# A change to a kernel

A Trainium2 kernel in Tile. Each change is traced through the code before it is run; then its result is given, and at the end why.

## The inputs

From the reference program:

~~~python
D_MODEL = 2048
BATCH = 1
SEQ = 256
DEPTH = 2
MOBA_WIDTH = D_MODEL // 2
MOBA_HEAD_DIM = 64
MOBA_HEADS = MOBA_WIDTH // MOBA_HEAD_DIM
MOBA_BLOCK = 256
MOBA_TOPK = 3
MOBA_Q_CHUNK = 16
ROPE_THETA = 500000.0
ROPE_DIM = MOBA_HEAD_DIM // 4
GMLP_WIDTH = D_MODEL - MOBA_WIDTH
GMLP_CHUNK = 128
GMLP_GROUP_DIM = 128
GMLP_GROUPS = GMLP_WIDTH // GMLP_GROUP_DIM
GMLP_LN_EPS = 1e-5
EVEN_IN_WIDTH = 3 * MOBA_WIDTH + 2 * GMLP_WIDTH
RWKV_HEAD_DIM = 64
RWKV_HEADS = D_MODEL // RWKV_HEAD_DIM
DECAY_LORA = 96
AAA_LORA = 96
MV_LORA = 64
GATE_LORA = 256
RWKV_GN_EPS = 64e-5
D_FF = ((8 * D_MODEL // 3 + 255) // 256) * 256
CONV_WIDTH = 3
NORM_EPS = 1e-6
N_EVEN = (DEPTH + 1) // 2
N_ODD = DEPTH // 2
N_VRES = max(N_ODD - 1, 0)
kernel_name = 'hybrid_moba_gmlp_rwkv7_convffn'
_first_inputs = setup_inputs
_narrow_inputs = setup_inputs
~~~

The reference program's inputs, by name, type and shape:

~~~text
x: float32 [1, 256, 2048]
mix_norm_g: float32 [2, 2048]
ffn_norm_g: float32 [2, 2048]
final_norm_g: float32 [2048]
even_w_in: float32 [1, 2048, 5120]
even_w_out: float32 [1, 2048, 2048]
sgu_ln_g: float32 [1, 1024]
sgu_ln_b: float32 [1, 1024]
sgu_w: float32 [1, 8, 128, 128]
sgu_b: float32 [1, 8, 128]
rwkv_mu: float32 [1, 6, 2048]
rwkv_w_rkv: float32 [1, 3, 2048, 2048]
rwkv_w_o: float32 [1, 2048, 2048]
rwkv_w0: float32 [1, 2048]
rwkv_w1: float32 [1, 2048, 96]
rwkv_w2: float32 [1, 96, 2048]
rwkv_a0: float32 [1, 2048]
rwkv_a1: float32 [1, 2048, 96]
rwkv_a2: float32 [1, 96, 2048]
rwkv_g1: float32 [1, 2048, 256]
rwkv_g2: float32 [1, 256, 2048]
rwkv_k_k: float32 [1, 2048]
rwkv_k_a: float32 [1, 2048]
rwkv_r_k: float32 [1, 2048]
rwkv_gn_g: float32 [1, 2048]
rwkv_gn_b: float32 [1, 2048]
rwkv_v0: float32 [0, 2048]
rwkv_v1: float32 [0, 2048, 64]
rwkv_v2: float32 [0, 64, 2048]
ffn_w_up: float32 [2, 2048, 11264]
ffn_conv_w: float32 [2, 3, 5632]
ffn_conv_b: float32 [2, 5632]
ffn_w_down: float32 [2, 5632, 2048]
~~~

## The kernel

This version passes the check below. Parts that the changes do not touch are left out, as marked.

~~~python
import math
from contextlib import ExitStack
import numpy as np
import concourse.bass as bass
import concourse.tile as tile
from concourse import bass_utils, bacc, mybir
from concourse._compat import with_exitstack
F32 = mybir.dt.float32
F32R = mybir.dt.float32r
AF = mybir.ActivationFunctionType
ALU = mybir.AluOpType
AX = mybir.AxisListType
PSUM = bass.MemoryType.PSUM
P = 128
D = 2048
S = 256
KT = D // P
DFF = 5632
FT = DFF // P
NEG = -1.0e30
VEC = {}
def _vec_layout():
    off = 0
    for name, n in (("mix0", 16), ("ffn0", 16), ("mix1", 16), ("ffn1", 16), ("fin", 16),
                    ("mu", 96), ("w0", 16), ("a0", 16), ("kk", 16), ("ka", 16), ("rk", 16),
                    ("gnb", 16), ("cw0", 132), ("cb0", 44), ("cw1", 132), ("cb1", 44)):
        VEC[name] = off
        off += n
    return off
NVEC = _vec_layout()
CST = {"ident": 0, "cos": 128, "sin": 384, "amask": 640, "tril": 1024}
NCST = 1024 + 128
LEVELS = (2, 4, 8, 16)
CSR = {"aq": 0, "m1": 256, "eye": 288, "lev": 320, "par": 384, "sel": 386, "rst": 388}
NCSR = 388 + 4 * 65
DEC = math.exp(-0.5) / 2
KO = 12
BANKS = {"pd": 2, "pa": 1, "sc": 3}
class Trunk:
    def __init__(self, ctx, tc, a):
        self.ctx, self.tc, self.nc, self.a = ctx, tc, tc.nc, a
        nc = self.nc
        self.const = ctx.enter_context(tc.tile_pool(name="const", bufs=1))
        self.xpool = ctx.enter_context(tc.tile_pool(name="xpool", bufs=1))
        self.wpool = ctx.enter_context(tc.tile_pool(name="wpool", bufs=1))
        self.spool = ctx.enter_context(tc.tile_pool(name="spool", bufs=1))
        self.ps = ctx.enter_context(tc.tile_pool(name="ps", bufs=1, space=PSUM))
        self.turn = 0
        self.x2 = [self.xpool.tile([P, 2, S], F32, name=f"x{k}") for k in range(KT // 2)]
        self.x = [self.x2[k // 2][:, k % 2] for k in range(KT)]
        self.vec = self.const.tile([P, NVEC], F32, name="vec")
        nc.sync.dma_start(self.vec[:, 0:16], a["vec"][:, 0:16])
        self.ident = self.const.tile([P, 128], F32, name="ident")
        self.mean_col = self.const.tile([P, 1], F32, name="mean_col")
        nc.gpsimd.memset(self.mean_col, 1.0 / D)
        warm = self.spool.tile([P, 1], F32, name="warm")
        nc.scalar.activation(warm, self.mean_col, AF.Gelu)
        self.mhalf = self.const.tile([P, 16], F32, name="mhalf")
        nc.gpsimd.memset(self.mhalf, -0.5)
    def bank(self, tag):
        return self.ps.tile([P, 512], F32, name=tag, bufs=BANKS[tag])
    def twin(self):
        return self.ps.tile([P, 2, 512], F32, name="pp")
    def dense_bank(self):
        self.turn += 1
        if self.turn % 4 < 2:
            return self.bank("pd")
        if self.turn % 4 == 2:
            self.two = self.twin()
        return self.two[:, self.turn % 2]
    def v(self, name, i=0, n=1):
        o = VEC[name] + i
        return self.vec[:, o:o + n]
    def load_w(self, src, n, np_=P):
        nc = self.nc
        raw = self.wpool.tile([P, 1024], F32, name="w_raw", bufs=4)
        if isinstance(src, list):
            n *= len(src)
            for i, s in enumerate(src):
                nc.sync.dma_start(raw[:np_, i * s.shape[-1]:(i + 1) * s.shape[-1]], s)
        else:
            nc.sync.dma_start(raw[:np_, :n], src)
        hi = self.wpool.tile([P, 1024], F32R, name="w_hi", bufs=3)
        lo = self.wpool.tile([P, 1024], F32R, name="w_lo", bufs=3)
        halves = [(slice(None, np_), slice(j, min(j + 512, n))) for j in range(0, n, 512)]
        for h in halves:
            nc.scalar.copy(hi[h], raw[h])
        for h in halves:
            nc.vector.tensor_sub(lo[h], raw[h], hi[h])
        return hi, lo
    def feed(self, blocks, pieces):
        nc = self.nc
        for src in blocks:
            n = src.shape[-1]
            raw = self.wpool.tile([P, 1024], F32, name="w_raw", bufs=4)
            nc.sync.dma_start(raw[:, :n], src)
            hi = self.wpool.tile([P, 1024], F32R, name="w_hi", bufs=3)
            lo = self.wpool.tile([P, 1024], F32R, name="w_lo", bufs=3)
            self.fed.append((hi, lo))
            for j in range(0, n, 512):
                e = min(j + 512, n)
                nc.scalar.copy(hi[:, j:e], raw[:, j:e])
                yield
            for j in range(0, n, pieces):
                nc.vector.tensor_sub(lo[:, j:j + pieces], raw[:, j:j + pieces], hi[:, j:j + pieces])
                yield
    def dense_f(self, xc, o, sub=2, n=None):
        nc = self.nc
        n = n or len(xc)
        for k in range(n):
            if k % 8 == 0:
                kn = min(8, n - k)
                self.fneed += (kn + 3) // 4
            if k % sub == 0:
                self.fneed += 1
                while self.fdone < self.fneed + AHEAD and next(self.feeder, self) is not self:
                    self.fdone += 1
                if k % 8 == 0:
                    hi, lo = self.fed.pop(0)
            j = k % 8 * P
            h, l = hi[:, j:j + P], lo[:, j:j + P]
            if k < n - 1:
                nc.tensor.matmul(o, h, xc[k], start=k == 0, stop=False)
            nc.tensor.matmul(o[:, 0:S], l, xc[k][:, 0:S], start=False, stop=False)
            if k == n - 1:
                nc.tensor.matmul(o, h, xc[k], start=False, stop=True)
            if (k + 1) % sub == 0:
                yield
    def dense_ag(self, src, xc, ps, mw=P, sub=None, n=None):
        nc = self.nc
        n = n or len(xc)
        w = mw * len(ps)
        step = 1024 // w
        load = lambda k0: self.load_w(src[:, k0 * w:min(k0 + step, n) * w], (min(k0 + step, n) - k0) * w)
        nxt = load(0)
        for k0 in range(0, n, step):
            kn = min(step, n - k0)
            hi, lo = nxt
            for k in range(k0, k0 + kn):
                if k == k0 + kn - 1 and k0 + kn < n:
                    nxt = load(k0 + kn)
                for i, o in enumerate(ps):
# ... lines 143 to 153 left out
                    if k == n - 1:
                        nc.tensor.matmul(o, h, xc[k], start=False, stop=True)
                if sub and (k + 1) % sub == 0:
                    yield
    def dense_a(self, src, xc, mw=P, ms=1, two=True):
        ps = [self.dense_bank()[:mw, 0:S * (1 + two)] for _ in range(ms)]
        for _ in self.dense_ag(src, xc, ps, mw):
            pass
        return ps
    def fold(self, out, o):
        t = self.spool.tile([P, S], F32, name="half", bufs=2)[:o.shape[0]]
        self.nc.scalar.copy(t, o[:, S:2 * S])
        self.nc.vector.tensor_add(out, o[:, 0:S], t)
    def accumulate(self, m, o):
        for h in range(0, o.shape[-1], S):
            self.nc.vector.tensor_add(self.x[m], o[:, h:h + S], self.x[m])
    def dense_bg(self, src, xc, ps, pre=lambda k: None, one=0):
        nc = self.nc
        n = KT
        def load(k0):
            pre(k0)
            cut = 1 if k0 < one else 2
            return [self.load_w(src[:, k * 512:(k + cut) * 512], 512 * cut) for k in range(k0, k0 + 2, cut)]
        nxt = load(0)
        for k0 in range(0, n, 2):
            cut = 1 if k0 < one else 2
            ws = nxt
            for k in (k0, k0 + 1):
                if k == k0 and k0 + 2 < n:
                    nxt = load(k0 + 2)
                j = (k - k0) % cut * 512
# ... lines 185 to 192 left out
    def dense_b(self, src, xc, pre=lambda k: None, one=0):
        ps = [self.dense_bank() for _ in range(2)]
        for _ in self.dense_bg(src, xc, ps, pre, one):
            pass
        return ps
    def norm_begin(self, g, pool, tag):
        self.ng = g
        self.nacc = None
        self.nxc = []
        self.npool, self.ntag = pool, tag
    def norm_square(self, k):
        nc = self.nc
        sq = self.spool.tile([P, S], F32, name="sq", bufs=2)
        nc.scalar.activation(sq, self.x[k], AF.Square)
        if k == KT - 1:
            self.nlast = sq
        elif k == 0:
            self.nacc = self.spool.tile([P, S], F32, name="sqacc")
            nc.gpsimd.tensor_scalar_add(self.nacc, sq, KT * 1e-6)
        else:
            nc.gpsimd.tensor_add(self.nacc, self.nacc, sq)
    def norm_gain(self, k):
        nc = self.nc
        x, g = self.x[k], self.v(self.ng, k)
        if self.ng == "fin":
            if k % 2 == 0:
                self.nxc.append(self.npool.tile([P, 2, S], F32, name=self.ntag))
            nc.scalar.activation(self.nxc[-1][:, k % 2], x, AF.Identity, scale=g)
        elif self.npool is not None:
            t = self.npool.tile([P, 2 * S], F32R, name=self.ntag)
# ... lines 223 to 226 left out
    def norm_feed(self, k):
        self.norm_square(k)
        self.norm_gain(k)
    def rsqrt_cols(self, out, src, eps):
        t = self.spool.tile([P, 16], F32, name="rs_tmp", bufs=2)
        n = out.shape[-1]
        self.nc.gpsimd.tensor_scalar_add(t[:, :n], src, eps)
        self.nc.gpsimd.tensor_tensor(out, t[:, :n], self.mhalf[:, :n], op=ALU.pow)
    def norm_end(self):
        nc = self.nc
# ... lines 237 to 241 left out
        self.rcol = self.spool.tile([P, 2], F32, name="rcol", bufs=2)
        ms = self.spool.tile([P, 2], F32, name="ms", bufs=2)
        nc.vector.tensor_copy(ms, ps[:, 0:2])
        nc.gpsimd.tensor_tensor(self.rcol, ms, self.mhalf[:, 0:2], op=ALU.pow)
        self.rb = self.spool.tile([P, S], F32, name="rb", bufs=1)
        pb = self.bank("pa")
# ... lines 248 to 253 left out
    def split(self, t, src):
        nc = self.nc
        hi, lo = t[:, 0:S], t[:, S:2 * S]
        if len(src.shape) == 3:
            hi, lo = (z.rearrange("p (c t) -> p c t", c=2) for z in (hi, lo))
        nc.scalar.copy(hi, src)
        nc.vector.tensor_sub(lo, src, hi)
    def residual(self, w, xc, ms=1):
        for m in range(0, KT, ms):
            for i, o in enumerate(self.dense_a(w[m // ms], xc, ms=ms, two=len(xc) >= KT and m < KT - 1)):
                self.accumulate(m + i, o)
                self.norm_feed(m + i)
    def first(self, k):
        self.nc.sync.dma_start(self.x2[k // 2], self.a["xT"][k // 2])
        for i in (k, k + 1):
            self.norm_gain(i)
    def even(self, xcp, ypool, ytag):
        nc, a = self.nc, self.a
        yc = [ypool.tile([P, 2 * S], F32R, name=ytag) for _ in range(KT)]
        with self.tc.tile_pool(name="even", bufs=1) as ev:
            self.norm_begin("mix0", xcp, "xc")
            xc = self.nxc
            ps0 = self.dense_b(a["w_evb"][0], xc, self.first, 2)
            for k in range(KT):
                self.norm_square(k)
            nc.sync.dma_start(self.ident, a["cst"][:, 0:128])
            lnb = ev.tile([P, 3, 1024], F32, name="lnb")
            c2 = ev.tile([P, NCST - 128], F32, name="cst2")
            wsT = ev.tile([P, 8, P], F32, name="wsT")
            cc = lambda n, w: c2[:, CST[n] - 128:CST[n] - 128 + w]
            def gains(b):
                cs = slice(512 * b, 512 * b + 512)
                nc.sync.dma_start(lnb[:, 0:2, cs], a["sgu_vec"][:, 0:2, cs].to_broadcast([P, 2, 512]))
            gains(0)
            def consts(k):
                if k == 6:
                    gains(1)
                elif k == 8:
                    nc.sync.dma_start(lnb[:, 2], a["sgu_vec"][:, 2].to_broadcast([P, 1024]))
                elif k == 10:
                    nc.sync.dma_start(wsT, a["sgu_wT"])
                elif k == 12:
                    nc.sync.dma_start(c2, a["cst"][:, 128:NCST])
                elif k == 14:
                    nc.sync.dma_start(self.vec[:, 16:NVEC], a["vec"][:, 16:NVEC])
            self.norm_end()
            vn = ev.tile([P, 2, 1024], F32, name="vn")
            for b in range(2):
                ps = ps0 if b == 0 else self.dense_b(a["w_evb"][b], xc, consts)
                for t in range(2):
                    gv = ev.tile([P, 4, P], F32, name="gv", bufs=2)
                    nc.scalar.activation(gv.rearrange("p a b -> p (a b)"), ps[t], AF.Gelu,
                                         scale=self.rcol[:, t:t + 1])
                    st = ev.tile([P, 4, 6], F32, name="st", bufs=2)
                    mv = ev.tile([P, 4, 2], F32, name="mv", bufs=2)
                    rs = ev.tile([P, 4], F32, name="rs", bufs=2)
# ... lines 310 to 320 left out
            wm = ev.tile([P, 8, P], F32, name="wm")
            nc.vector.tensor_mul(wm, wsT, cc("tril", P).unsqueeze(1).to_broadcast([P, 8, P]))
            for g in range(8):
                o, = self.dense_a(a["w_eva"][g], xc)
                u = ev.tile([P, S], F32, name="u", bufs=2)
                self.fold(u, o)
                nc.gpsimd.tensor_mul(u, u, self.rb)
                nc.scalar.activation(u, u, AF.Gelu)
                pm = self.bank("pa")
# ... lines 330 to 332 left out
                mx = ev.tile([P, 2, P], F32, name="mx", bufs=2)
                nc.vector.tensor_add(mx, pm[:, 0:S].rearrange("p (c t) -> p c t", c=2),
                                     lnb[:, 2, g * P:(g + 1) * P].unsqueeze(1).to_broadcast([P, 2, P]))
                nc.vector.tensor_mul(u, u, mx.rearrange("p c t -> p (c t)"))
                self.split(yc[8 + g], u)
            vt = ev.tile([P, 2, 1024], F32, name="vt")
            for b in range(2):
# ... lines 340 to 343 left out
            w = dict(vt=vt, xc=xc, cc=cc, qs=[ev.tile([P, S], F32, name=f"qs{i}") for i in range(2)])
            for n in ("cos", "sin"):
                w[n] = ev.tile([P, S], F32, name=n)
                nc.gpsimd.tensor_mul(w[n], cc(n, S), self.rb)
            for p in range(10):
                heads = self.heads_in(p, ev, w) if p < 8 else iter(())
                lead(heads, RL)
                weave((self.heads_values(p - 2, ev, w, yc), 3) if p >= 2 else (iter(()), 1),
                      (self.heads_scores(p - 1, ev, w), 4) if 1 <= p < 9 else (iter(()), 1),
                      (heads, 18 - RL))
        return yc[8:] + yc[:8]
    def heads_in(self, p, ev, w):
        nc = self.nc
        q = ev.tile([P, 2, S], F32, name="qk", bufs=3)
        for i in range(2):
            o = self.dense_bank()
            for k, _ in enumerate(self.dense_ag(self.a["w_eva"][8 + 2 * p + i], w["xc"], [o], sub=2)):
                if i and k == 4:
                    nc.vector.tensor_add(q[:, 0], q[:, 0], w["qs"][0])
                yield
            raw = ev.tile([P, S], F32, name="qraw", bufs=2)
            self.fold(raw, o)
            u = ev.tile([P, S], F32, name="qu", bufs=2)
# ... lines 367 to 373 left out
    def heads_scores(self, p, ev, w):
# ... lines 375 to 386 left out
        for h in range(2):
            e = ev.tile([P, 384], F32, name="e", bufs=4)
# ... lines 389 to 392 left out
        for e in es:
            mx = ev.tile([P, 4], F32, name="smx", bufs=4)
# ... lines 395 to 403 left out
    def heads_values(self, p, ev, w, yc):
# ... lines 405 to 408 left out
        for n, (e, mx) in zip(("pa", "sc"), zip(*w.pop(p))):
            rc = ev.tile([P, 2], F32, name="src", bufs=2)
# ... lines 411 to 416 left out
            pT = ev.tile([P, 384], F32, name="pT", bufs=2)
# ... lines 418 to 425 left out
        yield
        self.split(yc[p], po[:, 0:S])
    def ffn(self, l):
        nc, a = self.nc, self.a
        xc, hc = self.nxc, []
        with self.tc.tile_pool(name=f"ffn{l}", bufs=1) as fp:
            for j in range(FT):
# ... lines 433 to 435 left out
                gt = fp.tile([P, 2 + S], F32, name="gt", bufs=2)
                nc.gpsimd.memset(gt[:, 0:2], 0.0)
                self.fold(gt[:, 2:2 + S], og)
                nc.gpsimd.tensor_mul(gt[:, 2:2 + S], gt[:, 2:2 + S], self.rb)
                cv = fp.tile([P, S], F32, name="cv", bufs=2)
                nc.vector.tensor_scalar(cv, gt[:, 0:S], self.v(f"cw{l}", j), self.v(f"cb{l}", j),
# ... lines 442 to 446 left out
                sg = fp.tile([P, S], F32, name="sg", bufs=2)
                nc.scalar.activation(sg, cv, AF.Silu)
                up = fp.tile([P, S], F32, name="up", bufs=2)
                self.fold(up, ou)
                nc.gpsimd.tensor_mul(up, up, self.rb)
                nc.gpsimd.tensor_mul(up, up, sg)
                t = fp.tile([P, 2 * S], F32R, name="hc", bufs=FT)
                self.split(t, up)
# ... lines 455 to 458 left out
    def final(self, out):
        nc = self.nc
        for k, t in enumerate(self.nxc):
            for h in ((0, 1), (1, 2)) if k == 0 else ((0, 2),):
                e, rb = (nc.gpsimd, self.rb) if k % 3 == 2 else (nc.vector, self.pb)
                v = t[:, h[0]:h[1]]
                e.tensor_mul(v, v, rb.unsqueeze(1).to_broadcast([P, h[1] - h[0], S]))
                nc.sync.dma_start(out[k, :, h[0]:h[1]], v)
    def rwkv(self, xcp):
        nc, a, tc = self.nc, self.a, self.tc
        with ExitStack() as es:
            rp = es.enter_context(tc.tile_pool(name="rw", bufs=1))
            mp = es.enter_context(tc.tile_pool(name="rwm", bufs=16))
            cr = rp.tile([P, NCSR], F32, name="csr")
            nc.scalar.dma_start(cr, a["csr"])
            self.cc = lambda n, w, o=0: cr[:, CSR[n] + o:CSR[n] + o + w]
            hv = rp.tile([P, 4, 16], F32, name="hv")
# ... lines 476 to 480 left out
            vt = rp.tile([P, 2, D], F32, name="vt")
            tl = [rp.tile([P, 2 * S], F32R, name=f"tl{i}") for i in range(2)]
            sg = [rp.tile([P, 2 * S], F32R, name=f"sg{i}") for i in range(2)]
            with tc.tile_pool(name="rwh", bufs=1) as hp:
                hd, xv = [], []
                om = hp.tile([P, 16], F32, name="om")
                nc.vector.tensor_scalar(om, self.v("mu", 48, 16), -1.0, 1.0, op0=ALU.mult, op1=ALU.add)
                def spread(t, m):
                    nc.scalar.copy(t[:, 0:S], m)
                    nc.vector.tensor_sub(t[:, S:2 * S], m, t[:, 0:S])
                for k in range(KT):
                    t = hp.tile([P, 2 * S + 1], F32, name=f"hd{k}")
                    nc.gpsimd.memset(t[:, 0:1], 0.0)
                    hd.append(t)
                def first():
                    for k in range(KT):
# ... lines 497 to 499 left out
                        m = hp.tile([P, S], F32, name="mix", bufs=3)
# ... lines 501 to 503 left out
                        t = xcp.tile([P, 2 * S], F32R, name="xc")
# ... lines 505 to 507 left out
                def mix(i, k, pool, tag, bufs):
                    d = hd[k]
                    if i == 1:
                        nc.vector.tensor_sub(d[:, S + 1:2 * S + 1], d[:, 0:S], d[:, 1:S + 1])
                    m = pool.tile([P, S], F32, name=tag, bufs=bufs)
                    nc.vector.scalar_tensor_tensor(m, d[:, S + 1:2 * S + 1], self.v("mu", 16 * i + k),
                                                   d[:, 1:S + 1], op0=ALU.mult, op1=ALU.add)
                    return m
                def mixes(i, out, pool, tag):
                    for k in range(KT):
                        t = pool.tile([P, 2 * S], F32R, name=tag)
                        spread(t, mix(i, k, hp, "mix", 3))
                        out.append(t)
                        yield
                def value(b):
                    ps = [self.dense_bank() for _ in range(2)]
                    yield from self.dense_bg(a["w_v1"][b], xv, ps)
                    for t in range(2):
                        nc.scalar.copy(vt[:, t, b * 512:(b + 1) * 512], ps[t])
                    yield
                def lora(i, src, mw, ms, post):
# ... lines 529 to 534 left out
                    for k in range(KT):
                        if k % step == 0:
                            n = min(step, KT - k) * w
                            raw = self.wpool.tile([P, 1024], F32, name="w_raw", bufs=4)
                            nc.sync.dma_start(raw[:, :n], src[:, k * w:k * w + n])
                        for j in ms_:
                            c = k % step * w + j * mw
                            nc.tensor.matmul(ps[j], raw[:, c:c + mw], xc[k], start=k == 0, stop=k == KT - 1)
                        if k % 4 == 3:
                            for q in range(k + LA - 3, min(k + LA + 1, KT)):
                                xc.append(mix(i, q, hp, "mv", LA))
                                yield
                    post(ps)
                    yield
                def post_w(ps):
                    m = hp.tile([P, S], F32, name="mix", bufs=3)
                    nc.scalar.activation(m[:96], ps[0], AF.Tanh)
                    self.split(tl[0][:96], m[:96])
                def post_a(ps):
                    self.split(tl[1][:96], ps[0])
                def post_g(ps):
                    for i, o in enumerate(ps):
                        m = hp.tile([P, S], F32, name="mix", bufs=3)
                        nc.scalar.activation(m, o, AF.Tanh, scale=0.5)
                        nc.vector.tensor_scalar(m, m, 0.5, 0.5, op0=ALU.mult, op1=ALU.add)
                        self.split(sg[i], m)
# ... lines 561 to 565 left out
                f = first()
                lead(f, 4)
                v0 = value(0)
                for k in range(8):
                    lead(f, 2)
                    lead(v0, 1)
                    if k >= 4:
                        lead(lw, 1)
                weave((v0, 1), (value(1), 9), (lw, 17 - 4), (take(mk, 8), 8))
                weave((value(2), 9), (la, 17), (mk, 8))
                v3 = value(3)
                lead(v3, 1)
                weave((v3, 8), (lg, 17), (mr, MR))
            w = dict(xk=xk, xr=xr, vt=vt, tl=tl, sg=sg)
            with tc.tile_pool(name="rws", bufs=1) as sp:
                yc = []
                def part(n, end=KO):
                    for p in range(len(yc), min(len(yc) + n, end)):
                        t = mp.tile([P, 2 * S], F32R, name="mx")
                        self.split(t, vt[:, :, p * P:(p + 1) * P])
                        yc.append(t)
                def early(m0, m1):
                    for m in range(m0, m1):
                        o = self.bank("pd")
                        yield from self.dense_f(yc, o)
                        self.accumulate(m, o)
                blocks = [a[n][m][:, j:min(j + 1024, w_)] for n, m_, w_ in (("w_kr", 32, D), ("w_o1", KT, KO * P))
                          for m in range(m_) for j in range(0, w_, 1024)]
                self.fed, self.fneed, self.fdone = [], 0, 0
                self.feeder = self.feed(blocks, 2 * P)
                for j in range(9):
                    chain = self.quad(j - 1, sp, w) if j else iter(())
                    tail = self.quad_tail(j - 2, sp, w) if j > 1 else iter(())
                    if j == 8:
                        part(KO)
                        chain = chained(chain, self.quad_tail(7, sp, w))
                        drive(chain, tail, early(0, KT), KT * KO // 2)
                    else:
                        drive(chain, tail, self.quad_in(j, sp, w, part if j == 7 else None), 34)
            part(KT, KT)
            self.norm_begin("ffn1", xcp, "xc")
            self.residual(a["w_o1b"], yc[KO:], 2)
    def mm3(self, o, wh, wl, t, start, stop):
        xh, xl = t[:, 0:S], t[:, S:2 * S]
        k = wh.shape[0]
        self.nc.tensor.matmul(o, wh, xh[:k], start=start, stop=False)
        self.nc.tensor.matmul(o, wh, xl[:k], start=False, stop=False)
        self.nc.tensor.matmul(o, wl, xh[:k], start=False, stop=stop)
    def quad_in(self, j, sp, w, part):
        nc, a, cc, hv = self.nc, self.a, self.cc, self.hv
        tt, act = nc.vector.tensor_tensor, nc.scalar.activation
        c4 = lambda t: t.rearrange("p (c t) -> p c t", c=4)
        flat = lambda t: t.rearrange("p c t -> p (c t)")
        d = dict(E=sp.tile([P, 2, 4, 65], F32, name="E"), Ei=sp.tile([P, 2, 4, 65], F32, name="Ei"),
                 fs=sp.tile([P, 2, 3], F32, name="fs", bufs=2), kk=sp.tile([P, 2, S], F32, name="kkt"),
                 kp=sp.tile([P, 2, S], F32, name="kp"), ta=sp.tile([P, 2, S], F32, name="ta"),
                 n8=sp.tile([P, 2, 2, 4], F32, name="n8", bufs=2), n4=sp.tile([P, 2, 4], F32, name="n4", bufs=2),
                 ar=sp.tile([P, 2, 2, 4, 64], F32, name="ar", bufs=2))
        for z in range(2):
            p = 2 * j + z
            pk = self.bank("pd")
            dk = self.dense_f(w["xk"], pk)
            wh, wl = self.load_w(a["w_l2"][p, :, 0:2 * P], 2 * P)
            yield from take(dk, 3 if z == 0 else 1)
            pz = self.bank("pa")
            for i in range(2):
                self.mm3(pz[:, i * S:(i + 1) * S], wh[:96, i * P:(i + 1) * P], wl[:96, i * P:(i + 1) * P],
                         w["tl"][i], True, True)
            th = sp.tile([P, 4, 65], F32, name="th")
            nc.gpsimd.memset(th[:, :, 0:1], 0.0)
            act(th[:, :, 1:65], c4(pz[:, 0:S]), AF.Tanh, scale=0.5, bias=hv[:, 0, p:p + 1])
            ta = d["ta"][:, z]
            act(ta, pz[:, S:2 * S], AF.Tanh, scale=0.5, bias=hv[:, 1, p:p + 1])
            yield from take(dk, 1)
            nc.vector.tensor_scalar_add(th[:, :, 1:65], th[:, :, 1:65], 1.0)
            cs = sp.tile([P, 4, 65], F32, name="cs")
            nc.vector.tensor_tensor_scan(flat(cs), cc("rst", 260), flat(th), 0.0, op0=ALU.mult, op1=ALU.add)
            yield from take(dk, 1)
            tt(th, cs, cs[:, :, 32:33].to_broadcast([P, 4, 65]), op=ALU.subtract)
            E, Ei = d["E"][:, z], d["Ei"][:, z]
            act(flat(E), flat(th), AF.Exp, scale=-DEC)
            act(flat(Ei), flat(th), AF.Exp, scale=DEC)
            yield from take(dk, 1)
            tt(d["fs"][:, z], E[:, 0:3, 64], Ei[:, 1:4, 0], op=ALU.mult)
            kp = d["kp"][:, z]
            nc.vector.tensor_scalar(kp, ta, hv[:, 2, p:p + 1], hv[:, 3, p:p + 1], op0=ALU.mult, op1=ALU.add)
            nc.vector.tensor_scalar(ta, ta, 0.5, 0.5, op0=ALU.mult, op1=ALU.add)
            nc.gpsimd.tensor_mul(c4(ta), c4(ta), Ei[:, :, 1:65])
            yield from dk
            pr = self.bank("pd")
            dr = self.dense_f(w["xr"], pr)
            yield from take(dr, 1)
            kk = d["kk"][:, z]
            sq = sp.tile([P, S], F32, name="ksq")
            kr = sp.tile([P, S], F32, name="kr", bufs=2)
            self.fold(kr, pk)
            act(kk, kr, AF.Copy, scale=self.v("kk", p))
            act(sq, kr, AF.Square, scale=self.v("kk", p))
            nc.gpsimd.tensor_mul(kp, kr, kp)
            for _ in dr:
                if part and z:
                    part(2)
                yield
            ge = lambda t: t.rearrange("p (g e) t -> p g e t", e=2)
            rr = sp.tile([P, S], F32, name="kr", bufs=2)
            self.fold(rr, pr)
            tt(d["ar"][:, z, :, 0::3], ge(c4(rr)), ge(E)[:, :, :, 1:65], op=ALU.mult)
            nc.vector.scalar_tensor_tensor(rr, rr, self.v("rk", p), kp, op0=ALU.mult, op1=ALU.mult)
            if z == 0:
                w["sums"] = lambda: self.sums((sq, rr), d, 0)
# ... lines 676 to 679 left out
            if z == 0:
                w["sums"]()
    def sums(self, ts, d, z):
        nc = self.nc
        pb = self.bank("sc")
        for i, t in enumerate(ts):
            for c in range(2):
                nc.tensor.transpose(pb[:, i * S + c * P:i * S + (c + 1) * P], t[:, c * P:(c + 1) * P], self.ident)
        nc.vector.tensor_reduce(d["n8"][:, z].rearrange("p i n -> p (i n)"),
                                pb.rearrange("p (n t) -> p n t", t=64), axis=AX.X, op=ALU.add)
        n4 = d["n4"][:, z]
        nc.gpsimd.tensor_scalar_max(n4, d["n8"][:, z, 0], 1e-24)
        nc.gpsimd.tensor_tensor(n4, n4, self.mhalf[:, 0:4], op=ALU.pow)
    def quad(self, j, sp, w):
        nc, a, cc, vt = self.nc, self.a, self.cc, w["vt"]
        mm, tt = nc.tensor.matmul, nc.vector.tensor_tensor
        Q = range(2)
        hs = [slice(0, 64), slice(64, 128)]
        qs = [slice(32 * q, 32 * q + 32) for q in range(4)]
        c2 = lambda t: t.rearrange("p (c t) -> p c t", c=2)
        flat = lambda t: t.rearrange("p a t -> p (a t)")
        d = w[j]
        ar4 = [d["ar"][:, z].rearrange("p g (e a) t -> p (g e) (a t)", e=2) for z in Q]
        bk = sp.tile([P, 4, 256], F32, name="bk", tag="bkuv")
        pn = self.bank("sc")
        for z in Q:
            for c in range(2):
                for h in range(2):
                    mm(pn[hs[h], z * S + c * P:z * S + (c + 1) * P],
                       d["n4"][:, z, 2 * c + h:2 * c + h + 1].to_broadcast([P, 64]), self.ident,
                       start=True, stop=True)
        kp4 = d["kp"].rearrange("p z (c e t) -> p (z c) e t", c=2, e=2)
        Ei4 = d["Ei"].rearrange("p z (c e) t -> p (z c) e t", e=2)
        for e in range(2):
            nc.gpsimd.tensor_mul(bk[:, :, 192 * e:192 * e + 64], kp4[:, :, e], Ei4[:, :, e, 1:65])
        yield 1
        k2 = flat(d["kk"])
        tt(k2, k2, pn, op=ALU.mult)
        tt(bk[:, :, 64:192], d["ta"].rearrange("p z (c t) -> p (z c) t", c=2),
           d["kk"].rearrange("p z (c t) -> p (z c) t", c=2), op=ALU.mult)
        tt(d["ar"].rearrange("p z g a t -> p (z g) a t")[:, :, 1:3],
           d["kk"].rearrange("p z (g e t) -> p (z g) e t", g=2, e=2),
           d["E"].rearrange("p z (g e) t -> p (z g) e t", e=2)[:, :, :, 0:64], op=ALU.mult)
        yield 2
        AQ = sp.tile([P, 8, 2, P], F32, name="AQ")
        bk4 = [bk[:, 2 * z:2 * z + 2].rearrange("p c (e n) -> p (c e) n", e=2) for z in Q]
        for z in Q:
            if z:
                pp = self.twin()
            pqs = [pp[:, h] if z else self.bank("sc") for h in range(2)]
            for c in range(4):
                for h in range(2):
                    mm(pqs[h][:, c * P:(c + 1) * P], bk4[z][hs[h], c], ar4[z][hs[h], c], start=True, stop=True)
            for h in range(2):
                i = 4 * z + 2 * h
                tt(AQ[:, i:i + 2].rearrange("p i e t -> p i (e t)"), c2(pqs[h]),
                   cc("aq", 2 * P).unsqueeze(1).to_broadcast([P, 2, 2 * P]), op=ALU.mult)
        yield 2.5
        X = sp.tile([P, 8, 32], F32, name="X")
        Z = sp.tile([P, 8, 32], F32, name="Z")
        AT = lambda q, t: AQ[qs[q], :, 1 - q // 2, 32 * (t + q // 2 * 2):32 * (t + q // 2 * 2) + 32]
        for q in range(4):
            (nc.vector if q % 2 else nc.gpsimd).tensor_mul(
                Z[qs[q]], AT(q, q % 2), cc("m1", 32)[qs[q]].unsqueeze(1).to_broadcast([32, 8, 32]))
        tm = sp.tile([P, 2, 3, P], F32, name="tm")
        pts = [self.bank("sc") for _ in Q]
        for z in Q:
            for c in range(3):
                nc.tensor.transpose(pts[z][:, c * P:(c + 1) * P], bk4[z][:, c], self.ident)
            nc.scalar.copy(flat(tm[:, z]), pts[z][:, 0:384])
        tt(Z, Z, cc("eye", 32).unsqueeze(1).to_broadcast([P, 8, 32]), op=ALU.add)
        nc.vector.transpose(flat(X), flat(Z))
        yield 2.5
        for li, b in enumerate(LEVELS):
            fh = lambda t: t.rearrange("p (n two b) -> p n two b", two=2, b=b)[:, :, 0, :]
            pp = self.twin()
            py, pu = pp[:, 0], pp[:, 1]
            for i in range(8):
                for q in range(4):
                    mm(py[qs[q], i * 16:(i + 1) * 16], AT(q, q % 2)[:, i], fh(X[qs[q], i]), start=True, stop=True)
            Y = sp.tile([P, 8, 16], F32, name="Y")
            tt(Y, py[:, 0:128].rearrange("p (i n) -> p i n", i=8),
               cc("lev", 16, 16 * li).unsqueeze(1).to_broadcast([P, 8, 16]), op=ALU.mult)
            yield 1
            for i in range(8):
                for q in range(4):
                    mm(pu[qs[q], i * 16:(i + 1) * 16], Z[qs[q], i], Y[qs[q], i], start=True, stop=True)
            xf = X.rearrange("p i (n two b) -> p (i n) two b", two=2, b=b)[:, :, 0, :]
            tt(xf, pu[:, 0:128].rearrange("p (m b) -> p m b", b=b), xf, op=ALU.add)
            nc.vector.transpose(flat(Z), flat(X))
            yield 1.3
        Z6 = sp.tile([P, 8, 2, 32], F32, name="Z6")
        for i in range(2):
            nc.gpsimd.tensor_mul(Z6[:, :, i], Z, cc("par", 1, i).unsqueeze(2).to_broadcast([P, 8, 32]))
        pp = self.twin()
        py, pu = pp[:, 0], pp[:, 1]
        for i in range(8):
            for q in (0, 2):
                mm(py[qs[q + 1], i * 32:(i + 1) * 32], AT(q, 1)[:, i], X[qs[q], i], start=True, stop=True)
        Y3 = sp.tile([P, 8, 32], F32, name="Y3", tag="Yg")
        nc.vector.tensor_scalar_mul(flat(Y3)[qs[1]], py[qs[1], 0:S], -1.0)
        nc.scalar.mul(flat(Y3)[qs[3]], py[qs[3], 0:S], -1.0)
        vq = vt[:, :, 2 * j * P:2 * (j + 1) * P]
        UV = sp.tile([P, 2, 4, P], F32, name="UV", tag="bkuv")
        for e in range(2):
            nc.gpsimd.tensor_copy(UV[hs[e], :, e::2], vq[hs[e]].rearrange("p c (z n) -> p z c n", z=2))
        yield 1
        for i in range(8):
            for q in (0, 2):
                mm(pu[qs[q], i * 32:(i + 1) * 32], Y3[qs[q + 1], i], Z[qs[q + 1], i], start=True, stop=True)
        nc.vector.tensor_copy(Z6[qs[0], :, 1], pu[qs[0], 0:S].rearrange("p (i n) -> p i n", i=8))
        nc.scalar.copy(Z6[qs[2], :, 1], pu[qs[2], 0:S].rearrange("p (i n) -> p i n", i=8))
        Z = Z6.rearrange("p i two n -> p i (two n)")
        gng = sp.tile([P, 2, P], F32, name="gng", tag="Yg")
        nc.sync.dma_start(gng.rearrange("p z n -> p (z n)"),
                          a["gn_g"][:, 2 * j * P:2 * (j + 1) * P].to_broadcast([P, S]))
        on = sp.tile([P, 2, 4, 64], F32, name="on")
        bv = sp.tile([P, 2, 4, 64], F32, name="bv")
        on2 = on.rearrange("p z (c h) n -> p z c (h n)", c=2)
        s6 = sp.tile([P, 2, 4, 6], F32, name="s6")
        mv = sp.tile([P, 8, 2], F32, name="mv4")
        d.update(gng=gng, on=on, on2=on2, bv=bv, mv=mv)
        yield 1
        fss = sp.tile([P, 3, 4], F32, name="fss")
        for h in range(2):
            nc.gpsimd.tensor_mul(fss[:, :, h::2].rearrange("p c z -> p z c"), d["fs"],
                                 cc("sel", 1, h).unsqueeze(2).to_broadcast([P, 2, 3]))
        po = self.twin()
        for c in range(4):
# ... lines 809 to 816 left out
            for z in Q:
                for h in range(2):
                    mm(pc[hu, z, h * 64:h * 64 + 64], AQ[hv, 4 * z + 2 * h + g, e, 64 * (1 - e):64 * (2 - e)],
                       uh(z, h)[hv], start=c == 0, stop=c == 0 or h == 1)
            R = sp.tile([P, 2, P], F32, name="R", tag="Rg")
            nc.scalar.copy(R[hu], pc[hu])
            if c == 1:
                for z in Q:
                    nc.gpsimd.tensor_mul(bv[:, z].rearrange("p (c h) n -> p c h n", c=2),
                                         vq[:, :, z * P:(z + 1) * P].rearrange("p c (h n) -> p c h n", h=2),
                                         d["n8"][:, z, 1].rearrange("p (c h) -> p c h", c=2).unsqueeze(3)
# ... lines 828 to 842 left out
            for z in Q:
                for h in range(2):
                    mm(pc[hv, z, h * 64:h * 64 + 64], AQ[:, 4 * z + 2 * h + g, e, 64 * e:64 * e + 64], uh(z, h),
                       start=c == 0, stop=c == 0 or h == 1)
            if c < 3:
                sn = pU[:, :, P:P + 64]
                if c:
                    sn = sp.tile([P, 2, 64], F32, name="sr")
                    tt(sn, sr, pU[:, :, P:P + 64], op=ALU.add)
                st = sp.tile([P, 4, 64], F32, name="st")
                tt(st.rearrange("p (z h) n -> p z h n", z=2), sn.unsqueeze(2).to_broadcast([P, 2, 2, 64]),
                   fss[:, c].rearrange("p (z h) -> p z h", z=2).unsqueeze(3).to_broadcast([P, 2, 2, 64]), op=ALU.mult)
                if c < 2:
                    sr = sp.tile([P, 2, 64], F32, name="srs")
# ... lines 857 to 861 left out
    def moments(self, d, s6, g):
        for z in range(2):
            for h in range(2):
                i = 2 * g + h
                self.nc.vector.bn_stats(s6[:, z, i], d["on"][:, z, i])
                self.nc.vector.bn_aggr(d["mv"][:, 4 * z + i], s6[:, z, i])
    def quad_tail(self, j, sp, w):
        nc, a, vt, d = self.nc, self.a, w["vt"], w.pop(j)
        c2 = lambda t: t.rearrange("p (c t) -> p c t", c=2)
        on, on2, bv, mv, gng = (d[n] for n in ("on", "on2", "bv", "mv", "gng"))
        on8 = on.rearrange("p z i n -> p (z i) n")
        rs = sp.tile([P, 8], F32, name="rs4")
        self.rsqrt_cols(rs, mv[:, :, 1], 64e-5)
        mb = sp.tile([P, 8], F32, name="mb")
        nc.gpsimd.tensor_scalar_mul(mb, mv[:, :, 0], -1.0)
        nc.gpsimd.tensor_mul(mb, mb, rs)
        yield 1
        yield 1
        for i in range(8):
            nc.scalar.activation(on8[:, i], on8[:, i], AF.Identity, scale=rs[:, i:i + 1], bias=mb[:, i:i + 1])
            if i % 4 == 3:
                z = i // 4
                nc.gpsimd.tensor_mul(on2[:, z], on2[:, z], gng[:, z].unsqueeze(1).to_broadcast([P, 2, P]))
                nc.gpsimd.tensor_add(on[:, z], on[:, z], bv[:, z])
                yield 1
        yield 1
        wh2, wl2 = self.load_w([a["w_l2"][2 * j + z, :, 2 * P:4 * P] for z in range(2)], 2 * P)
        yield 1
        for z in range(2):
            p = 2 * j + z
            wh, wl = (t[:, 2 * z * P:2 * (z + 1) * P] for t in (wh2, wl2))
            pg = self.bank("sc")
            for i in range(2):
                self.mm3(pg[:, 0:S], wh[:, i * P:(i + 1) * P], wl[:, i * P:(i + 1) * P], w["sg"][i], i == 0, i == 1)
            g = sp.tile([P, S], F32, name="g", tag="Rg")
            nc.scalar.copy(g, pg[:, 0:S])
            for c in range(2):
                nc.tensor.transpose(pg[:, S + c * P:S + (c + 1) * P], on2[:, z, c], self.ident)
            nc.vector.scalar_tensor_tensor(vt[:, :, p * P:(p + 1) * P], c2(pg[:, S:2 * S]), self.v("gnb", p), c2(g),
                                           op0=ALU.add, op1=ALU.mult)
            yield 1
CW = 32.2
AHEAD = 5
RL = 5
LA, MR = 8, 14
def take(g, n):
    for _ in range(n):
        if next(g, g) is g:
            return
        yield
def lead(g, n):
    for _ in take(g, n):
        pass
def weave(*gens):
    live = [[g, n, 0] for g, n in gens]
    while live:
        e = min(live, key=lambda t: (t[2] + 0.5) / t[1])
        e[2] += 1
        if next(e[0], live) is live:
            live.remove(e)
def chained(*gens):
    for g in gens:
        yield from g
def drive(chain, side, fill, units):
    done = 0.0
    for wt in chain:
        next(side, None)
        done += wt * units / CW
        while done >= 1:
            next(fill, None)
            done -= 1
    for _ in chained(side, fill):
        pass
@with_exitstack
def tile_trunk(ctx: ExitStack, tc: tile.TileContext, a: dict, out):
    t = Trunk(ctx, tc, a)
    nc = t.nc
    with tc.tile_pool(name="xc", bufs=16) as xcp:
        t.xcp = xcp
        with tc.tile_pool(name="ye", bufs=16) as yp:
            yc = t.even(xcp, yp, "ye")
            t.norm_begin("ffn0", xcp, "xc")
            t.residual(a["w_out0"], yc)
        t.ffn(0)
        t.rwkv(xcp)
        t.ffn(1)
        t.final(out)
def _pack_a(w):
    k, m = w.shape
    return np.ascontiguousarray(
        w.reshape(k // P, P, m // P, P).transpose(2, 1, 0, 3).reshape(m // P, P, k))
def _pack_b(w):
    k, m = w.shape
    return np.ascontiguousarray(
        w.reshape(k // P, P, m // 512, 512).transpose(2, 1, 0, 3).reshape(m // 512, P, (k // P) * 512))
def _col(v):
    return np.asarray(v).reshape(-1, P).T
# ... lines 959 to 999 left out
def layout(x, mix_norm_g, ffn_norm_g, final_norm_g, even_w_in, even_w_out, sgu_ln_g, sgu_ln_b, sgu_w,
# ... lines 1001 to 1004 left out
    a = {}
    a["xT"] = np.ascontiguousarray(n(x)[0].T.reshape(KT // 2, 2, P, S).transpose(0, 2, 1, 3))
    mg, fg, mu = n(mix_norm_g), n(ffn_norm_g), n(rwkv_mu)[0]
    cw, cb = n(ffn_conv_w), n(ffn_conv_b)
# ... lines 1009 to 1018 left out
    perm = (np.arange(16)[:, None] * 64 + d).reshape(-1)
    qp, kp = _pack_a(q[:, perm]), _pack_a(k[:, perm])
    a["w_eva"] = np.concatenate([_pack_a(u), np.stack([qp, kp], 1).reshape(16, P, D)])
    a["w_evb"] = np.concatenate([_pack_b(vg), _pack_b(v)])
    wo = n(even_w_out)[0]
# ... lines 1024 to 1036 left out
    wo = n(rwkv_w_o)[0]
    a["w_o1"] = _pack_a(wo[:KO * P])
    a["w_o1b"] = np.ascontiguousarray(
        wo[KO * P:].reshape(KT - KO, P, 8, 256).transpose(2, 1, 0, 3).reshape(8, P, -1))
    nar = lambda t: np.ascontiguousarray(
        n(t)[0].reshape(KT, P, -1).transpose(1, 0, 2).reshape(P, -1))
    a["w_l1w"], a["w_l1a"] = nar(rwkv_w1), nar(rwkv_a1)
    a["w_l1g"] = nar(rwkv_g1)
# ... lines 1045 to 1051 left out
_RESULT = "out_0_dram"
def kernel(**inputs):
    arrays = layout(**inputs)
    nc = bacc.Bacc("TRN2", target_bir_lowering=False, num_devices=1)
    aps = {k: nc.dram_tensor(k, v.shape, F32, kind="ExternalInput").ap() for k, v in arrays.items()}
    out = nc.dram_tensor(_RESULT, (KT // 2, P, 2, S), F32, kind="ExternalOutput").ap()
    with tile.TileContext(nc) as tc:
        tile_trunk(tc, aps, out)
    r = bass_utils.run_bass_kernel_spmd(nc, [arrays], core_ids=[0])
    y = np.asarray(r.results[0][_RESULT])
    return np.ascontiguousarray(y.transpose(0, 2, 1, 3).reshape(D, S).T)[None]
~~~

## The check

Each version is built for the chip and then run in the instruction-level simulator with its race detector on. The run must end, and the outputs must be finite and agree with the reference within bounds. A version can fail by a data race, a semaphore race, a deadlock, NaN or inf, wrong values, a read of memory that it has not written, or a refusal by the build. The simulator fills memory that was never written with NaN and refuses most reads of bytes that still belong to an earlier tile. Tile gives a tile its slot at its first write; tiles of one tag take their slots in the order in which the code first writes them, while other ready work may be reordered; a deadlock over slots is found when the kernel is built.

## Change 1, to the kernel above

~~~diff
--- before.py
+++ after.py
@@ -113,7 +113,7 @@
                 self.fneed += (kn + 3) // 4
             if k % sub == 0:
                 self.fneed += 1
-                while self.fdone < self.fneed + AHEAD and next(self.feeder, self) is not self:
+                while self.fdone < self.fneed + self.ahead and next(self.feeder, self) is not self:
                     self.fdone += 1
                 if k % 8 == 0:
                     hi, lo = self.fed.pop(0)
@@ -587,22 +587,26 @@
                 def early(m0, m1):
                     for m in range(m0, m1):
                         o = self.bank("pd")
-                        yield from self.dense_f(yc, o)
+                        yield from self.dense_f(yc[:KO], o)
                         self.accumulate(m, o)
                 blocks = [a[n][m][:, j:min(j + 1024, w_)] for n, m_, w_ in (("w_kr", 32, D), ("w_o1", KT, KO * P))
                           for m in range(m_) for j in range(0, w_, 1024)]
-                self.fed, self.fneed, self.fdone = [], 0, 0
+                self.fed, self.fneed, self.fdone, self.ahead = [], 0, 0, AHEAD
                 self.feeder = self.feed(blocks, 2 * P)
+                def lastly():
+                    for _ in range(KO, KT):
+                        part(1, KT)
+                        yield 1
                 for j in range(9):
                     chain = self.quad(j - 1, sp, w) if j else iter(())
                     tail = self.quad_tail(j - 2, sp, w) if j > 1 else iter(())
                     if j == 8:
                         part(KO)
-                        chain = chained(chain, self.quad_tail(7, sp, w))
-                        drive(chain, tail, early(0, KT), KT * KO // 2)
+                        self.ahead = 3
+                        chain = chained(chain, self.quad_tail(7, sp, w), lastly())
+                        drive(chain, tail, early(0, KT), KT * KO // 2, 14)
                     else:
                         drive(chain, tail, self.quad_in(j, sp, w, part if j == 7 else None), 34)
-            part(KT, KT)
             self.norm_begin("ffn1", xcp, "xc")
             self.residual(a["w_o1b"], yc[KO:], 2)
     def mm3(self, o, wh, wl, t, start, stop):
@@ -701,6 +705,11 @@
         d = w[j]
         ar4 = [d["ar"][:, z].rearrange("p g (e a) t -> p (g e) (a t)", e=2) for z in Q]
         bk = sp.tile([P, 4, 256], F32, name="bk", tag="bkuv")
+        kp4 = d["kp"].rearrange("p z (c e t) -> p (z c) e t", c=2, e=2)
+        Ei4 = d["Ei"].rearrange("p z (c e) t -> p (z c) e t", e=2)
+        for e in range(2):
+            nc.gpsimd.tensor_mul(bk[:, :, 192 * e:192 * e + 64], kp4[:, :, e], Ei4[:, :, e, 1:65])
+        yield 3
         pn = self.bank("sc")
         for z in Q:
             for c in range(2):
@@ -708,11 +717,6 @@
                     mm(pn[hs[h], z * S + c * P:z * S + (c + 1) * P],
                        d["n4"][:, z, 2 * c + h:2 * c + h + 1].to_broadcast([P, 64]), self.ident,
                        start=True, stop=True)
-        kp4 = d["kp"].rearrange("p z (c e t) -> p (z c) e t", c=2, e=2)
-        Ei4 = d["Ei"].rearrange("p z (c e) t -> p (z c) e t", e=2)
-        for e in range(2):
-            nc.gpsimd.tensor_mul(bk[:, :, 192 * e:192 * e + 64], kp4[:, :, e], Ei4[:, :, e, 1:65])
-        yield 1
         k2 = flat(d["kk"])
         tt(k2, k2, pn, op=ALU.mult)
         tt(bk[:, :, 64:192], d["ta"].rearrange("p z (c t) -> p (z c) t", c=2),
@@ -720,7 +724,7 @@
         tt(d["ar"].rearrange("p z g a t -> p (z g) a t")[:, :, 1:3],
            d["kk"].rearrange("p z (g e t) -> p (z g) e t", g=2, e=2),
            d["E"].rearrange("p z (g e) t -> p (z g) e t", e=2)[:, :, :, 0:64], op=ALU.mult)
-        yield 2
+        yield 2.5
         AQ = sp.tile([P, 8, 2, P], F32, name="AQ")
         bk4 = [bk[:, 2 * z:2 * z + 2].rearrange("p c (e n) -> p (c e) n", e=2) for z in Q]
         for z in Q:
@@ -734,7 +738,7 @@
                 i = 4 * z + 2 * h
                 tt(AQ[:, i:i + 2].rearrange("p i e t -> p i (e t)"), c2(pqs[h]),
                    cc("aq", 2 * P).unsqueeze(1).to_broadcast([P, 2, 2 * P]), op=ALU.mult)
-        yield 2.5
+        yield 3.5
         X = sp.tile([P, 8, 32], F32, name="X")
         Z = sp.tile([P, 8, 32], F32, name="Z")
         AT = lambda q, t: AQ[qs[q], :, 1 - q // 2, 32 * (t + q // 2 * 2):32 * (t + q // 2 * 2) + 32]
@@ -749,7 +753,7 @@
             nc.scalar.copy(flat(tm[:, z]), pts[z][:, 0:384])
         tt(Z, Z, cc("eye", 32).unsqueeze(1).to_broadcast([P, 8, 32]), op=ALU.add)
         nc.vector.transpose(flat(X), flat(Z))
-        yield 2.5
+        yield 3.5
         for li, b in enumerate(LEVELS):
             fh = lambda t: t.rearrange("p (n two b) -> p n two b", two=2, b=b)[:, :, 0, :]
             pp = self.twin()
@@ -760,14 +764,14 @@
             Y = sp.tile([P, 8, 16], F32, name="Y")
             tt(Y, py[:, 0:128].rearrange("p (i n) -> p i n", i=8),
                cc("lev", 16, 16 * li).unsqueeze(1).to_broadcast([P, 8, 16]), op=ALU.mult)
-            yield 1
+            yield 0.85
             for i in range(8):
                 for q in range(4):
                     mm(pu[qs[q], i * 16:(i + 1) * 16], Z[qs[q], i], Y[qs[q], i], start=True, stop=True)
             xf = X.rearrange("p i (n two b) -> p (i n) two b", two=2, b=b)[:, :, 0, :]
             tt(xf, pu[:, 0:128].rearrange("p (m b) -> p m b", b=b), xf, op=ALU.add)
             nc.vector.transpose(flat(Z), flat(X))
-            yield 1.3
+            yield 1.05
         Z6 = sp.tile([P, 8, 2, 32], F32, name="Z6")
         for i in range(2):
             nc.gpsimd.tensor_mul(Z6[:, :, i], Z, cc("par", 1, i).unsqueeze(2).to_broadcast([P, 8, 32]))
@@ -886,7 +890,6 @@
                 yield 1
         yield 1
         wh2, wl2 = self.load_w([a["w_l2"][2 * j + z, :, 2 * P:4 * P] for z in range(2)], 2 * P)
-        yield 1
         for z in range(2):
             p = 2 * j + z
             wh, wl = (t[:, 2 * z * P:2 * (z + 1) * P] for t in (wh2, wl2))
@@ -900,7 +903,7 @@
             nc.vector.scalar_tensor_tensor(vt[:, :, p * P:(p + 1) * P], c2(pg[:, S:2 * S]), self.v("gnb", p), c2(g),
                                            op0=ALU.add, op1=ALU.mult)
             yield 1
-CW = 32.2
+CW = 34.5
 AHEAD = 5
 RL = 5
 LA, MR = 8, 14
@@ -922,11 +925,11 @@
 def chained(*gens):
     for g in gens:
         yield from g
-def drive(chain, side, fill, units):
+def drive(chain, side, fill, units, more=0):
     done = 0.0
     for wt in chain:
         next(side, None)
-        done += wt * units / CW
+        done += wt * units / (CW + more)
         while done >= 1:
             next(fill, None)
             done -= 1
~~~

### Trace

1. The diff, in order.
 - `dense_f`: the look-ahead bound changes from `AHEAD` to `self.ahead`; tags `w_raw`, `w_hi`, `w_lo`.
 - `early` passes `yc[:KO]`; `self.ahead` is initialised to 5 and set to 3 at j = 8.
 - New generator `lastly`: `part(1, KT)` four times, chained after `quad_tail(7)`; it reads `vt` and writes tag `mx`. `part(KT, KT)` after the loop is removed.
 - `drive` gains `more`, which is 14 at j = 8.
 - `quad`: the gpsimd writes of `bk` go before `pn` (tag `sc`), with `yield 3` between.
 - Other `quad` weights change, `CW` becomes 34.5, and `quad_tail` loses one `yield 1` after `load_w`.

2. Is `self.ahead` defined before use? `dense_f` is called by `quad_in` and `early`. Both run inside the `for j` loop, after `self.fed, self.fneed, self.fdone, self.ahead = [], 0, 0, AHEAD`. Defined.

3. Does look-ahead 3 still emit each piece before its reader? A 1024-column block yields 2 copies and 4 subtractions, 6 pieces. `dense_f` adds `(8+3)//4 = 2` plus 1 per pair of k, also 6. At k = 0 of block b, `fneed` is 6b+3, covering both hi halves and the first lo piece, which include all that k = 0, 1 read. With 3 ahead, pieces up to 6b+6 are out. The 512-column `w_o1` blocks give 1+2 = 3 pieces against `(4+3)//4 + 2 = 3`. At the switch `fdone` may already exceed the bound; the `while` then does nothing. `fed.pop(0)` always finds its block, since its first piece is at or below `fneed`. Any non-negative look-ahead is enough.

4. Does the `yield 3` let `quad_in(j)` overwrite single-slot tiles that `quad(j-1)` still reads? `E`, `Ei`, `kkt`, `kp`, `ta` have one slot each. Step 2 of `quad` reads `kk`, `ta`, `E`. Before it, 3 × 34 / 34.5 = 2.96, so 2 fill units run. `quad_in` starts with `take(dk, 3)` at z = 0, so units 1 to 3 are matmul pairs. The write `act(ta, pz[:, S:2 * S], ...)` is traced on the fourth `next`, and the `E` exponentials on the sixth. After step 2 the total is 5.5 × 0.9855 = 5.4, 5 units, but the old readers are by then traced. At j = 8 the fill is `early`, which touches none of these tiles. The margin is one unit, and it holds.

5. Is `bk` safe earlier? Its tag `bkuv` is shared with the previous quad's `UV`, whose readers were traced when the previous chain ran out. Its sources `kp` and `Ei` come from the earlier `quad_in`. Its middle columns 64:192 are still written by `tt(bk[:, :, 64:192], ...)` before `bk4` is read. `pn` reads `n4`, now later still. The gpsimd operands are all SBUF, so the Trainium skill's rule that GpSimd cannot touch PSUM is kept. Nothing opens here.

6. Does `quad_tail(j-2)` still finish reading `on`, `bv`, `mv`, `gng` before `quad(j-1)` makes new ones? The tail now has 7 yields: two, two in the loop, one, and one per z. Its seventh call follows chain step 7, inside the levels loop. Steps 1 to 4 are bk, kk, AQ, X, and steps 5 to 12 are the four levels. `Y3` (tag `Yg`, shared with `gng`) comes at step 13, `on` at step 14, and `R` (tag `Rg`, shared with `g`) later. The tail is done before all of them.

7. Can the slots of `w_hi` deadlock? There are three slots. The tail's load is held from call 6 to call 7. Fill units then: floor(13.35 × 0.9855) = 13, then 14 after step 6. Those lie in `dr` of z = 0 (units 9 to 16), where the `w_l2` load of `quad_in` has already been consumed by `mm3`. Holders are the tail's load, the current block and the next, and the block before has all its readers traced. The tail's `pg` precedes the `sums` bank request, which comes after unit 16, about step 10. No cycle follows. At j = 8, `quad_tail(7)` holds its load over about two units, with no other `w_l2` load present.

8. Is `part` in `quad_in(7)` still after its writers? It is called 7 times, 2 tiles each, capped at 12. The sixth call (p = 10, 11, written by `quad_tail(5)`) falls near unit 30, about weight 30 of the chain. `quad_tail(5)` ends at step 7, about weight 15. The removed yield makes it earlier.

9. Does `lastly` read finished `vt`? At j = 8, `part(KO)` leaves `len(yc) == 12`. `lastly` takes p = 12, 13, 14, 15, ranges `(12, min(13, 16))` through `(15, min(16, 16))`. Columns 12, 13 come from `quad_tail(6)`, the side, exhausted at step 7 of `quad(7)`. Columns 14, 15 come from `quad_tail(7)`, which `chained` exhausts first. The z = 1 write of `vt` is traced before the first trip.

10. Does the growing `yc` disturb `early`? `dense_f(yc[:KO], o)` takes a fixed list of 12, so `n` stays 12 for every m even after `yc` reaches 16. The `w_o1` blocks hold KO × P columns, which matches. `residual(a["w_o1b"], yc[KO:], 2)` is evaluated after `drive` returns; `drive` runs the whole chain, so four tiles are there.

11. Does tag `mx` have room? `bufs=16` and at most 16 `yc` tiles are made. The lines making `xr` are left out. If `xr` shares the tag, its last reads are in `quad_in(7)`, fully traced before j = 8, so the slots come free.

12. Does the pace lose work? At j = 8 the printed `quad` weights sum to 22.1 and the rest are left out. Whatever the sum, `for _ in chained(side, fill): pass` drains the fill, and `next(fill, None)` tolerates an early end. Pacing affects order only.

13. Weighing. No step ended in a fault. The riskiest new access is the later read of `kk`, `ta` and `E` in `quad`, closed by `take(dk, 3 if z == 0 else 1)` against 2 fill units. Next is `lastly` reading `vt`, closed by the order in `chained`. The forecast is a pass, with small doubt from the left-out lines of `quad_in` and `quad`.

Verdict before the run: it passes the check (chance of passing: 90 in 100).

### Result

The version passed the check.

## Why change 1 passed

A near version read memory that it had not written, or went out of bounds:

~~~text
RuntimeError: Attempt to read data for sbuf tensor w_hi_20191 (id: 2862) accessed memory that's potentially conflicting with
  - w_hi_20082 (line 97, id: 2845)
~~~

From that version to this one:

~~~diff
--- before.py
+++ after.py
@@ -588,5 +588,5 @@
                     for m in range(m0, m1):
                         o = self.bank("pd")
-                        yield from self.dense_f(yc, o)
+                        yield from self.dense_f(yc[:KO], o)
                         self.accumulate(m, o)
                 blocks = [a[n][m][:, j:min(j + 1024, w_)] for n, m_, w_ in (("w_kr", 32, D), ("w_o1", KT, KO * P))
@@ -903,6 +903,5 @@
             nc.vector.scalar_tensor_tensor(vt[:, :, p * P:(p + 1) * P], c2(pg[:, S:2 * S]), self.v("gnb", p), c2(g),
                                            op0=ALU.add, op1=ALU.mult)
-            if z or j < 7:
-                yield 1
+            yield 1
 CW = 34.5
 AHEAD = 5
~~~

The easiest place to break is the list `yc`, which now grows while `early` is still running. `lastly` appends tiles 12 to 15 through `part(1, KT)`, and `drive` then drains the remaining fill. `dense_f` sets `n = n or len(xc)` when each generator starts. `yield from self.dense_f(yc[:KO], o)` hands it a list of exactly 12, so `n` stays 12 for every m.

The near version passed `yc` itself. An m started after the first `lastly` trip would get n = 13 or more. Row m of `w_o1` is fed as a 1024-column and a 512-column block, and `feed` writes only columns 0:512 of the second. At k = 12, j = 12 % 8 × 128 = 512, so `hi[:, j:j + P]` reads columns 512:640. Those bytes were not written for this tile and still belong to an earlier `w_hi` tile.

The message fits: `w_hi_20191` conflicts with `w_hi_20082`, two tiles of one tag. That k = 12 is the reading matmul is likely, since the message prints neither m nor k.

The deciding rule comes from the check and its message: most reads of bytes that still belong to an earlier tile are refused, and the near version's was. The last four contraction tiles belong to `self.residual(a["w_o1b"], yc[KO:], 2)`.

The trace in hindsight. Step 10 decided it: "`dense_f(yc[:KO], o)` takes a fixed list of 12, so `n` stays 12 for every m", with the 1536 columns of `w_o1` to match. It did not follow what an unsliced `yc` would read, and step 13 named two other accesses as riskiest. Recounted: 6 pieces against 6 and 3 against 3 (step 3), 2 units before `kk` is read (step 4), 7 tail yields (step 6), 13 then 14 units (step 7), weights of 22.1 (step 12). Step 11 left open whether `xr` shares tag `mx`, and step 13 doubted unprinted lines of `quad_in` and `quad`; the pass does not show whether the tag is shared, only that neither point makes a fault in the simulator. Nothing was run on a chip.

To carry over. When a change lets a list grow while a generator that takes `len` of it may still be started, check that the consumer gets a slice whose length matches the columns its weight blocks actually write.
